# A change to a kernel

A Trainium2 kernel in raw Bass. Each change is traced through the code before it is run; then its result is given, and at the end why.

## The inputs

From the reference program:

~~~python
D_MODEL = 1024
BATCH = 1
SEQ = 256
DEPTH = 2
CHUNK = 64
N_BRANCH = 4
W_BRANCH = 512
LRU_HEADS = 8
LRU_BLOCK = W_BRANCH // LRU_HEADS
LRU_CONV = 4
LRU_C = 8.0
SWA_HEADS = 8
SWA_KV_HEADS = 2
SWA_HEAD_DIM = W_BRANCH // SWA_HEADS
SWA_WINDOW = 128
SWA_PREV_CHUNKS = SWA_WINDOW // CHUNK - 1
ROPE_THETA = 10000.0
MLSTM_HEADS = 4
MLSTM_HEAD_DIM = W_BRANCH // MLSTM_HEADS
CONV_WIDTH = 31
D_FF = 2816
FFN_RESIDUAL = 0.5
PLE_DIM = 256
N_NORMS = 4
LN_EPS = 1e-5
DEEPNORM_ALPHA = (2 * DEPTH) ** 0.25
DEEPNORM_BETA = (8 * DEPTH) ** -0.25
MASK_VALUE = -1e30
_COLS = (W_BRANCH, W_BRANCH,
         SWA_HEADS * SWA_HEAD_DIM, SWA_KV_HEADS * SWA_HEAD_DIM, SWA_KV_HEADS * SWA_HEAD_DIM,
         W_BRANCH, W_BRANCH, W_BRANCH, W_BRANCH, MLSTM_HEADS, MLSTM_HEADS,
         W_BRANCH, W_BRANCH,
         N_BRANCH * D_MODEL)
SPLIT_POINTS = tuple(int(c) for c in np.cumsum(_COLS)[:-1])
N_IN = int(sum(_COLS))
MLSTM_F_COL = SPLIT_POINTS[9]
~~~

The reference program's inputs, by name, type and shape:

~~~text
x: float32 [1, 256, 1024]
p: float32 [2, 1, 256, 256]
ln_g: float32 [2, 4, 1024]
ln_b: float32 [2, 4, 1024]
ffn_w_in: float32 [2, 2, 1024, 5632]
ffn_w_out: float32 [2, 2, 2816, 1024]
w_in: float32 [2, 1024, 8968]
b_in: float32 [2, 8968]
conv_w: float32 [2, 4, 512]
conv_b: float32 [2, 512]
w_rg: float32 [2, 2, 8, 64, 64]
b_rg: float32 [2, 2, 512]
lru_lambda: float32 [2, 512]
sinks: float32 [2, 8]
dw_w: float32 [2, 31, 512]
dw_b: float32 [2, 512]
cln_g: float32 [2, 512]
cln_b: float32 [2, 512]
w_br: float32 [2, 4, 512, 1024]
w_out: float32 [2, 1024, 1024]
ple_w: float32 [2, 256, 1024]
ple_gate_w: float32 [2, 1024, 1024]
ple_gate_b: float32 [2, 1024]
~~~

## The kernel

This version passes the check below. Parts that the changes do not touch are left out, as marked.

~~~python
from contextlib import ExitStack
import numpy as np
import concourse.bass as bass
from concourse import mybir
F32 = mybir.dt.float32
F32R = mybir.dt.float32r
ALU = mybir.AluOpType
ACT = mybir.ActivationFunctionType
AX_X = mybir.AxisListType.X
P = 128
DEPTH = 2
T = 256
TT = T // P
D = 1024
KD = D // P
DFF = 2816
NFF = DFF // 256
W = 512
KW = W // P
NB = 4
L = 64
NCH = T // L
PAD = L
TAPS = 31
LTAPS = 4
HEADS_C = 4
ALPHA = float((2 * DEPTH) ** 0.25)
# ... lines 28 to 51 left out
PC_DB, PC_CG, PC_CLB = 104, 108, 112
ROWS0 = 116
PC_DW = 116
PC_G = PC_DW + TAPS * KW
PC_B = PC_G + 32
PCN = PC_B + 32
# ... lines 58 to 79 left out
def build(nc, x, p, ln_g, ln_b, ffn_w_in, ffn_w_out, w_in, b_in, conv_w, conv_b, w_rg, b_rg,
# ... lines 81 to 83 left out
    with ctx:
        def sb(name, shape, dt=F32):
            return ctx.enter_context(nc.sbuf_tensor(name, shape, dt))
        def sem(name):
            return ctx.enter_context(nc.semaphore(name))
# ... lines 89 to 91 left out
        xtok = sb("xtok", [P, TT, D])
        big = sb("big", [P, 2176])
        r = big[:, 0:TT * D].rearrange("p (t d) -> p t d", t=TT)
        g_bc = sb("g_bc", [P, D])
        b_bc = sb("b_bc", [P, D])
        wide = sb("wide", [P, 2080])
        xT = wide[:, 0:KD * T].rearrange("p (k t) -> p k t", k=KD)
        xhi = sb("xhi", [P, KD, PAD + T], F32R)
        xlo = sb("xlo", [P, KD, PAD + T], F32R)
# ... lines 101 to 104 left out
        S = sb("S", [P, 8, 1024])
        kc = sb("kc", [P, K_N])
        pc = sb("pc", [P, DEPTH, PCN])
# ... lines 108 to 110 left out
        cvb = sb("cvb", [P, W])
# ... lines 112 to 116 left out
        rstd = sb("rstd", [P, TT])
        stats = sb("stats", [P, TT, 2, 6])
        mv = sb("mv", [P, TT, 2])
        lam4 = sb("lam4", [P, DEPTH, KW])
# ... lines 121 to 129 left out
        axp = wide[:, 0:KW * (T + LTAPS - 1)].rearrange("p (m t) -> p m t", m=KW)
        vext = wide[:, 1040:1040 + 1032].rearrange("p (s h e) -> p s h e", s=2, h=4)
        merged = xT
# ... lines 133 to 135 left out
        E1 = b_bc[:, 0:512].rearrange("p (h t) -> p h t", h=4)
# ... lines 137 to 140 left out
        kr = S[:, 3, 0:2 * (PAD + T)].rearrange("p (m t) -> p m t", m=2)
# ... lines 142 to 147 left out
        ps = ctx.enter_context(nc.psum_tensor("ps", [P, 8, 512], F32))
# ... lines 149 to 187 left out
        gb_in = sem("gb_in")
        gelu_made = sem("gelu_made")
        glu_made = sem("glu_made")
        h_made = sem("h_made")
        hc_T = sem("hc_T")
        hc_made = sem("hc_made")
        hhi_made = sem("hhi_made")
# ... lines 195 to 201 stand in the diff
        lay_in = sem("lay_in")
        mean_done = sem("mean_done")
        mhi_made = sem("mhi_made")
        mlo_made = sem("mlo_made")
        num_done = sem("num_done")
        om_made = sem("om_made")
# ... lines 208 to 231 left out
        rows_in = [sem(f"rows_in{l}") for l in range(DEPTH)]
# ... lines 233 to 240 left out
        u_made = sem("u_made")
        var_made = sem("var_made")
        vec_step = sem("vec_step")
        vw_made = sem("vw_made")
        whi_made = sem("whi_made")
        wlo_made = sem("wlo_made")
# ... lines 247 to 253 stand in the diff
        z_made = sem("z_made")
        zs_made = sem("zs_made")
        phi = bhi[:, 0, 0:2, :]
        plo = blo[:, 0, 0:2, :]
        block = ctx.enter_context(nc.Block())
        @block.sync
        def _(sp):
            def chunk(c, src, shape, j=0):
                slot = c % RING
                if not (isinstance(j, int) and c < RING):
                    sp.wait_ge(wlo_made, RING * j + (c - RING + 1))
# ... lines 265 to 270 left out
                for u in range(2):
                    a = (slice(None), slice(None), u) if len(shape) == 3 else \
                        (slice(None), slice(u * shape[0] // 2, (u + 1) * shape[0] // 2))
                    sp.dma_start(dst[a], src[a]).then_inc(raw_full[slot], 16)
            def tiles(w, k0, kn, c0, cn):
                return w.rearrange("(k p) n -> p k n", p=P)[:, k0:k0 + kn, c0:c0 + cn]
            def ffn(c0, l, f):
# ... lines 278 to 286 left out
                with sp.Fori(1, NFF - 1) as j:
# ... lines 288 to 291 left out
            for t in range(TT):
                sp.dma_start(xtok[:, t, :], x[0, P * t:P * t + P, :]).then_inc(x_in, 16)
            sp.dma_start(kc[:, K_ID:K_ID + P], consts[:, K_ID:K_ID + P]).then_inc(ident_in, 16)
            for l in range(DEPTH):
                base = l * CHUNKS
                ffn(base + AT_FFN1, l, 0)
                for g, off in enumerate(GROUPS):
                    for kk in range(2):
# ... lines 300 to 302 left out
                        else:
                            chunk(c, tiles(w_in[l], 4 * kk, 4, off, W), (4, W))
                c = base + AT_STEP
                for n in ORDER:
                    for hf_ in range(2):
                        for kk in range(2):
                            chunk(c, tiles(w_in[l], 4 * kk, 4, GATES + n * D + hf_ * W, W), (4, W))
                            c += 1
                        chunk(c, tiles(w_br[l, n], 0, 4, hf_ * W, W), (4, W))
                        c += 1
                for kk in range(2):
                    for cg in range(2):
                        chunk(c, tiles(w_out[l], 4 * kk, 4, cg * W, W), (4, W))
                        c += 1
                ffn(base + AT_FFN2, l, 1)
                chunk(base + AT_PW, tiles(ple_w[l], 0, 2, 0, D), (2, D))
                c = base + AT_PG
                for kk in range(2):
# ... lines 321 to 330 stand in the diff
        def _(pool):
            step = [0]
            def link(ins):
                step[0] += 1
                ins.then_inc(pool_step, 1)
                pool.wait_ge(pool_step, step[0])
            def load_gb(l, i):
                for dst, src in ((g_bc, ln_g), (b_bc, ln_b)):
                    pool.dma_start(dst[:, :], src[l, i:i + 1, :].to_broadcast([P, D])).then_inc(gb_in, 16)
            def load_layer(l):
# ... lines 341 to 348 left out
                pool.dma_start(cvb[:, :], b_in[l:l + 1, C_V:C_V + W].to_broadcast([P, W])).then_inc(lay_in, 16)
                pool.dma_start(bvb[:, :], b_in[l:l + 1, B_V:B_V + P].to_broadcast([P, P])).then_inc(lay_in, 16)
                pool.dma_start(snk[:, :], sinks[l:l + 1, :].to_broadcast([P, 8])).then_inc(lay_in, 16)
            def convolution(l):
# ... lines 353 to 355 left out
                for k in range(TAPS):
                    if k == 0:
                        for m in range(n):
                            ins = nc.gpsimd.tensor_scalar(yc[:, m, :], gl[:, m, 0:T], pc[:, l, PC_DW + m:PC_DW + m + 1],
                                                          pc[:, l, PC_DB + m:PC_DB + m + 1], ALU.mult, ALU.add)
                    else:
                        prod = g_bc[:, 0:n * T].rearrange("p (m t) -> p m t", m=n)
                        for m in range(n):
                            w = PC_DW + KW * k + m
                            ins = nc.gpsimd.tensor_scalar(prod[:, m, :], gl[:, m, k:k + T], pc[:, l, w:w + 1], 0.0,
                                                          ALU.mult, ALU.add)
                        link(ins)
                        ins = nc.gpsimd.tensor_tensor(yc[:, 0:n, :], yc[:, 0:n, :], prod, ALU.add)
# ... lines 369 to 371 left out
            nc.gpsimd.memset(xhi[:, :, 0:PAD].bitcast(F32), 0.0)
            nc.gpsimd.memset(xlo[:, :, 0:PAD].bitcast(F32), 0.0)
            nc.gpsimd.memset(half[:, :], -0.5)
            nc.gpsimd.memset(ones_d[:, :], 1.0 / W)
            link(nc.gpsimd.memset(wbd[:, :, :], 0.0))
            for l in range(DEPTH):
# ... lines 378 to 399 left out
            for l in range(DEPTH):
                for i in range(4):
                    nn = 4 * l + i
                    for t in range(TT):
                        pool.wait_ge(var_made, 2 * nn + t + 1)
                        link(nc.gpsimd.tensor_scalar(rstd[:, t:t + 1], mv[:, t, 1:2], EPS, None, ALU.add))
                        nc.gpsimd.tensor_tensor(rstd[:, t:t + 1], rstd[:, t:t + 1], half[:, 0:1],
                                                ALU.pow).then_inc(rstd_made, 1)
                    if i == 1:
# ... lines 409 to 424 stand in the diff
                        load_gb((nn + 1) // 4, (nn + 1) % 4)
                    if i == 1:
                        if l + 1 < DEPTH:
                            load_layer(l + 1)
        @block.scalar
        def _(act):
            made = [0]
            step = [0]
            def link(ins):
                step[0] += 1
                ins.then_inc(act_step, 1)
                act.wait_ge(act_step, step[0])
            def hi(c, j=0, kv=False):
# ... lines 438 to 441 left out
                if kv:
                    src = raw[:, slot, 0:1024].rearrange("p (k n) -> p k n", k=4)
                    dst = whi[:, slot, 0:1536].rearrange("p (k n) -> p k n", k=4)
                    for h in range(2):
                        for u in range(2):
                            nc.scalar.copy(dst[:, :, 128 * h + 64 * u:128 * h + 64 * u + 64],
                                           src[:, :, 64 * h:64 * h + 64])
                    nc.scalar.copy(dst[:, :, 256:384], src[:, :, 128:256]).then_inc(whi_made, 1)
                else:
                    nc.scalar.copy(whi[:, slot, :], raw[:, slot, :]).then_inc(whi_made, 1)
            def his(upto, kv=()):
                while made[0] < min(upto, DEPTH * CHUNKS):
                    hi(made[0], kv=made[0] in kv)
                    made[0] += 1
            def ffn(c0, n0, middle=None):
                def group(n, c, par, j=0):
# ... lines 458 to 462 left out
                    nc.scalar.copy(hhi[:, par, :, :], hf[:, :, :]).then_inc(hhi_made, 1)
# ... lines 464 to 466 left out
                if middle is not None:
                    middle()
                with act.Fori(0, (NFF - 1) // 2) as j:
                    for u in range(2):
                        hi(c + 3 * u, 2 * j)
                        hi(c + 3 * u + 1, 2 * j)
# ... lines 473 to 491 stand in the diff
                                               func, bias=pc[:, l, col + m:col + m + 1])
                ins.then_inc(signal, 1)
            def flat(bank, n):
                return ps[:, bank:bank + n, :].rearrange("p a b -> p (a b)")
            his(1)
            split_x(0)
            for l in range(DEPTH):
                base = l * CHUNKS
                kv = (base + AT_STEP - 2, base + AT_STEP - 1)
                ffn(base + AT_FFN1, 2 * l * NFF)
# ... lines 502 to 508 stand in the diff
                def group(g):
                    his(base + AT_IN + 2 * g + 4, kv)
                    act.wait_ge(chunk_used, base + AT_IN + 2 * g + 2)
                    his(base + AT_IN + 2 * g + 5, kv)
                group(0)
                evac(l, sg, ACT.Sigmoid, bias_col(D_G), 0, sgd_made)
# ... lines 515 to 517 left out
                evac(l, axp[:, :, LTAPS - 1:], ACT.Identity, bias_col(A_X), 0, ax_made)
                act.wait_ge(f_abs, l + 1)
                nc.scalar.activation(S[0:4, 7, 768:1024], S[0:4, 7, 512:768], ACT.Exp, scale=-1.0).then_inc(f_exp, 1)
# ... lines 521 to 524 left out
                evac(l, s4(6), ACT.Identity, bias_col(C_Q), 0, cq_made)
# ... lines 526 to 530 left out
                for m in range(KW):
                    nc.scalar.activation(s4(5)[:, m, :], s4(3)[:, m, :], ACT.Exp, scale=lam4[:, l, m:m + 1])
                for m in range(KW):
                    ins = nc.scalar.activation(s4(0)[:, m, :], s4(3)[:, m, :], ACT.Tanh, scale=lam4[:, l, m:m + 1])
                ins.then_inc(a_made, 1)
                group(5)
                evac(l, s4(7), ACT.Identity, bias_col(C_K), 2, ck_made)
                act.wait_ge(om_made, l + 1)
                nc.scalar.activation(S[:, 0, :], S[:, 3, :], ACT.Sqrt, scale=-1.0).then_inc(om_sqrt, 1)
                act.wait_ge(e_arg, l + 1)
                nc.scalar.activation(S[:, 1, :], S[:, 1, :], ACT.Exp, scale=-1.0)
                nc.scalar.activation(b_bc[:, 0:512], b_bc[:, 0:512], ACT.Exp, scale=-1.0).then_inc(e_made, 1)
                nc.scalar.activation(emm[:, :, :], acol[:, 2:4, :], ACT.Exp, scale=-1.0).then_inc(emm_made, 1)
                group(6)
                act.wait_ge(bA_made, l + 1)
                nc.scalar.copy(bhi[:, 0, :, :], s4(5)).then_inc(bhi_made, 1)
# ... lines 547 to 550 left out
                evac(l, qraw, ACT.Identity, bias_col(B_Q), 0, bq_made)
                group(9)
                evac(l, qraw[:, 4:6, :], ACT.Identity, PC_K2, 2, bk_made, tiles=2)
                for s in range(8):
                    n = ORDER[s // 2]
                    if s == 4:
                        act.wait_ge(chunk_used, base + AT_STEP + 3 * s)
                        act.wait_ge(bD_made, l + 1)
                        nc.scalar.copy(bhi[:, 1, :, :], s4(1)).then_inc(bhi_made, 1)
                    his(base + AT_STEP + 3 * s + 4)
                    if s == 0:
                        act.wait_ge(bC_made, l + 1)
                        nc.scalar.copy(bhi[:, 1, :, :], s4(3)).then_inc(bhi_made, 1)
# ... lines 564 to 567 left out
                    evac(l, sg, ACT.Sigmoid, bias_col(GATES + n * D + (s % 2) * W), 0, sig_made)
                    if s == 1:
                        act.wait_ge(s_done, l + 1)
                        for pr in range(2):
                            ins = nc.scalar.activation(S[:, 6 + pr, :], flat(4 + 2 * pr, 2), ACT.Identity, scale=0.125)
# ... lines 573 to 579 left out
                    if s == 3:
# ... lines 581 to 583 left out
                        for m in range(KW):
                            ins = nc.scalar.activation(s4(1)[:, m, :], yc[:, m, :], ACT.Silu,
                                                       scale=pc[:, l, PC_CG + m:PC_CG + m + 1],
                                                       bias=pc[:, l, PC_CLB + m:PC_CLB + m + 1])
                        ins.then_inc(bD_made, 1)
                    if s == 4:
                        act.wait_ge(p_T, l + 1)
                        for pr in range(2):
                            ins = nc.scalar.copy(S[:, 4 + pr, :], flat(4 + 2 * pr, 2))
                        ins.then_inc(pt_made, 1)
                    if s == 5:
                        act.wait_ge(bB_made, l + 1)
                        nc.scalar.copy(bhi[:, 0, :, :], s4(2)).then_inc(bhi_made, 1)
                for h in range(2):
                    act.wait_ge(prod_made, 8 * l + 7 + h)
# ... lines 599 to 611 stand in the diff
                    z = S[:, 5 + t, W * c:W * c + W]
                    nc.scalar.activation(z, z, ACT.Sigmoid).then_inc(zs_made, 1)
                    if a == 0:
                        his(base + CHUNKS + 1)
                    if a == 2:
# ... lines 617 to 623 stand in the diff
            step = [0]
            def link(ins):
                step[0] += 1
                ins.then_inc(vec_step, 1)
                dve.wait_ge(vec_step, step[0])
            def lo(c, j=0, kv=False):
                slot = c % RING
                dve.wait_ge(whi_made, c + 1 + RING * j)
                if kv:
# ... lines 633 to 635 left out
                    for a, b, w in [(0, 0, 64), (64, 0, 64), (128, 64, 64), (192, 64, 64), (256, 128, 128)]:
                        ins = nc.vector.tensor_tensor(dst[:, :, a:a + w], src[:, :, b:b + w],
                                                      high[:, :, a:a + w].bitcast(F32), ALU.subtract)
                    ins.then_inc(wlo_made, 1)
                else:
                    nc.vector.tensor_tensor(wlo[:, slot, :], raw[:, slot, :], whi[:, slot, :].bitcast(F32),
                                            ALU.subtract).then_inc(wlo_made, 1)
            def los(upto, kv=()):
                while made[0] < min(upto, DEPTH * CHUNKS):
                    lo(made[0], kv=made[0] in kv)
                    made[0] += 1
            def ffn(c0, n0, middle=None):
                def group(n, par):
# ... lines 649 to 655 left out
                    nc.vector.tensor_tensor(hlo[:, par, :, :], hf[:, :, :], hhi[:, par, :, :].bitcast(F32),
                                            ALU.subtract).then_inc(hlo_made, 1)
                los(c0 + 4)
                c = made[0]
                group(n0, 0)
                if middle is not None:
                    middle()
                with dve.Fori(0, (NFF - 1) // 2) as j:
                    for u in range(2):
                        lo(c + 3 * u, 2 * j)
                        lo(c + 3 * u + 1, 2 * j)
# ... lines 667 to 689 stand in the diff
                nn = 4 * l + i
# ... lines 691 to 703 stand in the diff
                    if c == 1:
                        link(ins)
                        nc.vector.bn_aggr(mv[:, t, :], stats[:, t, :, :].rearrange("p a b -> p (a b)")).then_inc(var_made, 1)
                    if a == 2:
                        normalise(0)
# ... lines 709 to 715 stand in the diff
            def ffn_quarters(n, last_chunk):
                def make(a, t, c):
                    if a < 3:
                        dve.wait_ge(down_done, 3 * n + a + 1)
                    else:
                        dve.wait_ge(chunk_used, last_chunk + 1)
                    residual(t, c, ps[:, 4 + 2 * t + c, :])
                return [(t, c, lambda a=a, t=t, c=c: make(a, t, c)) for a, (t, c) in enumerate(BY_TOKENS)]
            def log1p(t, s, e, q, pl, between=None):
                link(nc.vector.tensor_scalar(s, e, 2.0, None, ALU.add))
# ... lines 726 to 729 left out
                if between is not None:
                    between()
                for k in (13, 11, 9, 7, 5, 3):
                    link(nc.vector.scalar_tensor_tensor(pl, pl, 1.0 / k, q, ALU.add, ALU.mult))
                link(nc.vector.scalar_tensor_tensor(t, pl, 1.0, s, ALU.add, ALU.mult))
            def conv_taps(l, k0, k1):
                m = KW - 1
                for k in range(k0, k1):
                    w = pc[:, l, PC_DW + KW * k + m:PC_DW + KW * k + m + 1]
                    src = gl[:, m, k:k + T]
                    if k == 0:
                        ins = nc.vector.tensor_scalar(yc[:, m, :], src, w, pc[:, l, PC_DB + m:PC_DB + m + 1],
                                                      ALU.mult, ALU.add)
                    else:
                        ins = nc.vector.scalar_tensor_tensor(yc[:, m, :], src, w, yc[:, m, :], ALU.mult, ALU.add)
# ... lines 745 to 748 left out
            def branch_low(slot, src, count):
                dve.wait_ge(bhi_made, count)
                nc.vector.tensor_tensor(blo[:, slot, :, :], src, bhi[:, slot, :, :].bitcast(F32),
                                        ALU.subtract).then_inc(blo_made, 1)
            def merged_low(l, h):
                dve.wait_ge(mhi_made, 2 * l + h + 1)
                nc.vector.tensor_tensor(xlo[:, 4 * h:4 * h + 4, PAD:PAD + T], merged[:, 4 * h:4 * h + 4, :],
                                        xhi[:, 4 * h:4 * h + 4, PAD:PAD + T].bitcast(F32),
                                        ALU.subtract).then_inc(mlo_made, 1)
                los(l * CHUNKS + AT_OUT + 2 + h)
            def parameters():
                for l in range(DEPTH):
                    dve.wait_ge(prow_T, l + 1)
                    nc.vector.tensor_copy(pc[:, l, 0:ROWS0], ps[:, 2 + l, 0:ROWS0])
                    nc.vector.tensor_copy(pc[:, l, ROWS0:PC_G], ps[:, 2 + l, P:P + TAPS * KW])
                    nc.vector.tensor_copy(pc[:, l, PC_G:PCN], ps[:, 2 + l, 2 * P:2 * P + 64]).then_inc(pc_made, 1)
            def decay_arguments():
                dve.wait_ge(pc_made, DEPTH)
                for l in range(DEPTH):
                    lam = pc[:, l, PC_LAM:PC_LAM + 4]
# ... lines 769 to 771 left out
                    if l + 1 < DEPTH:
                        link(ins)
                    else:
                        ins.then_inc(lam_abs, 1)
            def recurrence_rates():
                dve.wait_ge(lam_exp, 1)
                log1p(spt[:, 4, :], spt[:, 2, :], spt[:, 1, :], spt[:, 3, :], spt[:, 4, :])
                link(nc.vector.tensor_scalar(spt[:, 4, :], spt[:, 4, :], 2.0, None, ALU.mult))
                link(nc.vector.tensor_tensor(spt[:, 4, :], spt[:, 4, :], spt[:, 5, :], ALU.add))
# ... lines 781 to 787 stand in the diff
                ffn(base + AT_FFN1, 2 * l * NFF)
                los(base + AT_IN + 1)
                if l == 0:
                    parameters()
                norm(l, 0, ffn_quarters(2 * l, base + AT_IN - 1), base + AT_IN + 2)
                if l == 0:
                    decay_arguments()
                def group(g):
                    los(base + AT_IN + 2 * g + 4, kv)
                    dve.wait_ge(chunk_used, base + AT_IN + 2 * g + 2)
# ... lines 798 to 804 stand in the diff
                if l == 0:
                    recurrence_rates()
                los(base + AT_IN + 4, kv)
                rw = [S[0:4, 7, 256 * k:256 * k + 256] for k in range(4)]
                rt = [S[0:4, 6, 256 * k:256 * k + 256] for k in range(4)]
                group(1)
                dve.wait_ge(sgd_made, l + 1)
                for m in range(KW):
                    ins = nc.vector.scalar_tensor_tensor(
                        gl[:, m, TAPS - 1:], ps[:, 2 + m // 2, 256 * (m % 2):256 * (m % 2) + 256],
                        pc[:, l, bias_col(D_A) + m:bias_col(D_A) + m + 1], sg[:, m, :], ALU.add, ALU.mult)
# ... lines 816 to 820 left out
                nc.vector.tensor_scalar(rw[0], ps[0:4, 7, 0:256], bif[:, 0:1], None, ALU.add)
                link(nc.vector.tensor_scalar(rw[1], ps[0:4, 7, 256:512], bif[:, 1:2], None, ALU.add))
# ... lines 823 to 828 left out
                link(nc.vector.scalar_tensor_tensor(rw[1], rt[3], -2.0, rw[1], ALU.mult, ALU.add))
                link(nc.vector.tensor_tensor_scan(rt[0], kc[0:4, K_ONE:K_ONE + T], rw[1], 0.0, ALU.mult, ALU.add))
                link(nc.vector.tensor_tensor(rows[:, 0, :], rw[0], rt[0], ALU.subtract))
                link(nc.vector.tensor_tensor_scan(rows[:, 1, :], rows[:, 0, :], rows[:, 0, :], 0.0, ALU.max, ALU.max))
                nc.vector.tensor_tensor(rows[:, 2, :], rows[:, 1, :], rt[0], ALU.add).then_inc(rows_made, 1)
                group(3)
                dve.wait_ge(ax_made, l + 1)
                for k in range(LTAPS):
                    for m in range(KW):
                        u = s4(1)[:, m, :]
                        w = pc[:, l, PC_CW + KW * k + m:PC_CW + KW * k + m + 1]
                        if k == 0:
                            ins = nc.vector.tensor_scalar(u, axp[:, m, 0:T], w, pc[:, l, PC_CB + m:PC_CB + m + 1],
                                                          ALU.mult, ALU.add)
                        else:
                            ins = nc.vector.scalar_tensor_tensor(u, axp[:, m, k:k + T], w, u, ALU.mult, ALU.add)
# ... lines 845 to 854 left out
                nc.vector.scalar_tensor_tensor(S[:, 3, :], S[:, 3, :], 1.0, S[:, 0, :], ALU.add,
# ... lines 856 to 858 left out
                for h in range(4):
                    mt = ps[:, 5 + h // 2, 256 * (h % 2):256 * (h % 2) + 256]
                    nc.vector.tensor_scalar(E0[:, h, :], mt, acol[:, 0, h:h + 1], 0.0, ALU.subtract, ALU.max)
                    ins = nc.vector.tensor_scalar(E1[:, h, :], mt[:, P:T], acol[:, 1, h:h + 1], 0.0,
                                                  ALU.subtract, ALU.max)
                ins.then_inc(e_arg, 1)
                group(6)
                for t in range(TT):
                    ins = nc.vector.tensor_tensor(
                        vext[:, t, :, 0:P], ps[:, t, :].rearrange("p (h e) -> p h e", h=4),
                        cvb[:, :].rearrange("p (h e) -> p h e", h=4), ALU.add)
# ... lines 870 to 872 left out
                for m in range(KW):
                    ins = nc.vector.tensor_tensor_scan(s4(3)[:, m, :], s4(5)[:, m, :], s4(4)[:, m, :], 0.0,
                                                       ALU.mult, ALU.add)
# ... lines 876 to 907 left out
                nc.vector.tensor_tensor(vw[:, :, :], ps[:, 3, :].rearrange("p (c e) -> p c e", c=NCH),
                                        bvb[:, :].unsqueeze(1).to_broadcast([P, NCH, P]), ALU.add).then_inc(vw_made, 1)
                for s in range(8):
# ... lines 911 to 913 left out
                    if s == 0:
# ... lines 915 to 926 left out
                        nc.vector.memset(kr[:, :, 0:PAD], 0.0)
                        link(nc.vector.tensor_tensor(qraw, qraw, cos.to_broadcast([P, 6, T]), ALU.mult))
                        for g in range(2):
                            a, b = (q[:, 2 * g:2 * g + 2, :].rearrange("p h (c q) -> p c h q", c=NCH) for q in (qraw, qrot))
                            nc.vector.tensor_tensor(qr[:, g], a, b, ALU.add)
                        nc.vector.tensor_tensor(kr[:, :, PAD:], qraw[:, 4:6, :], qrot[:, 4:6, :], ALU.add).then_inc(rope_made, 1)
                    if s == 2:
# ... lines 934 to 946 left out
                        nc.vector.tensor_tensor(soft[:, 2, :], sk[:, :], soft[:, 1, :], ALU.subtract)
                        pf = S[:, 6:8, :].rearrange("p a (h j) -> p (a h) j", h=8)
                        nc.vector.tensor_tensor(pf, pf, soft[:, 1, :].unsqueeze(2).to_broadcast([P, 16, P]),
                                                ALU.subtract).then_inc(p_arg, 1)
# ... lines 951 to 954 left out
                        nc.vector.tensor_tensor(yc, yc, ps[:, 4, 0:256].unsqueeze(1).to_broadcast([P, KW, T]),
                                                ALU.subtract).then_inc(d_made, 1)
                    if s == 3:
                        dve.wait_ge(p_exp, l + 1)
                        link(nc.vector.tensor_reduce(soft[:, 0, :], pf, AX_X, ALU.add))
                        link(nc.vector.tensor_tensor(soft[:, 0, :], soft[:, 0, :], soft[:, 3, :], ALU.add))
# ... lines 961 to 965 left out
                        nc.vector.tensor_scalar(S[:, 1, 0:256], ps[:, 5, 0:256], EPS, None, ALU.add).then_inc(dvar_made, 1)
# ... lines 967 to 984 left out
                    else:
                        dve.wait_ge(prod_made, 8 * l + s)
                        link(nc.vector.tensor_tensor(S[:, 3, :], br, S[:, 0, :], ALU.mult))
                        nc.vector.tensor_tensor(half_m, half_m, S[:, 3, :], ALU.add).then_inc(prod_made, 1)
# ... lines 989 to 998 left out
                def embed():
# ... lines 1000 to 1003 left out
                    nc.vector.tensor_tensor(plo, pT.rearrange("p (k t) -> p k t", k=2), phi.bitcast(F32),
                                            ALU.subtract).then_inc(plo_made, 1)
# ... lines 1006 to 1010 left out
                def gate(a):
# ... lines 1012 to 1016 left out
                    nc.vector.tensor_tensor(S[:, 5 + t, W * c:W * c + W], ps[:, 2 + 2 * t + c, :],
                                            S[:, 4, W * c:W * c + W], ALU.add).then_inc(z_made, 1)
                def embedded(a, t, c):
                    if a == 0:
                        gate(0)
                    if a < 3:
                        gate(a + 1)
                    if a == 0:
                        los(base + CHUNKS + 1)
                    e = S[:, 5 + t, W * c:W * c + W]
                    dve.wait_ge(zs_made, 4 * l + a + 1)
                    link(nc.vector.tensor_tensor(e, e, ps[:, 6 * t + c, :], ALU.mult))
# ... lines 1029 to 1040 stand in the diff
            def mm3(dst, a_hi, a_lo, b_hi, b_lo, start, stop):
                nc.tensor.matmul(dst, a_hi, b_hi, start=start, stop=False, skip_group_check=True)
                nc.tensor.matmul(dst, a_hi, b_lo, start=False, stop=False, skip_group_check=True)
                return nc.tensor.matmul(dst, a_lo, b_hi, start=False, stop=stop, skip_group_check=True)
            def weights(c, k, n):
                slot = c % RING
                return [w[:, slot, 0:k * n].rearrange("p (k n) -> p k n", k=k) for w in (whi, wlo)]
# ... lines 1048 to 1051 left out
            def x_high(n, k):
                pe.wait_ge(xhi_made, 4 * n + k // 2 + 1)
            def fresh_chunk(c, kk, n, cols, banks, first, last, signal=None):
# ... lines 1055 to 1063 left out
                for m in range(4):
# ... lines 1065 to 1069 left out
                    if m == 1 and signal is not None:
                        ins.then_inc(signal, 1)
                ins.then_inc(chunk_used, 1)
            def cm_chunk(c, kk, bank, bh, bl, first=True, last=True, fresh=None):
                if fresh is not None:
                    slot = c % RING
                    fresh_chunk(c, kk, fresh, lambda w, k, m: w[:, slot, W * k + P * m:W * k + P * m + P],
# ... lines 1077 to 1080 left out
                w, v = weights(c, 4, W)
# ... lines 1082 to 1088 left out
            def tm_chunk(c, kk, kn, bank, cgs, ah, al, first, last, signal=None):
                w, v = weights(c, kn, W * len(cgs))
                for t in range(TT):
                    for i, cg in enumerate(cgs):
                        for k in range(kn):
                            ins = mm3(ps[:, bank + 2 * t + cg, :],
                                      ah(kk + k)[:, P * t:P * t + P], al(kk + k)[:, P * t:P * t + P],
                                      w[:, k, W * i:W * i + W], v[:, k, W * i:W * i + W],
                                      start=first and k == 0, stop=last and k == kn - 1)
                        if (t, cg) != (1, 1) and signal is not None:
                            ins.then_inc(signal, 1)
                ins.then_inc(chunk_used, 1)
            def tm_one(c, kk, bank, cg, signal=None, fresh=None):
                chunk_ready(c)
                w, v = weights(c, 4, W)
                for t in range(TT):
                    if t == 1 and fresh is not None:
# ... lines 1106 to 1110 left out
                    if t == 0 and signal is not None:
                        ins.then_inc(signal, 1)
                ins.then_inc(chunk_used, 1)
            def ffn(c0, n0, version, middle=None, late=None):
                def gate_up(n, c, j=0, fresh=False):
                    if fresh:
                        if n > 0:
                            pe.wait_ge(h_made, 2 * n)
                        for kk in range(2):
                            slot = (c + kk) % RING
                            fresh_chunk(c + kk, kk, version,
                                        lambda w, k, m: w[:, slot, W * k + 256 * (m % 2) + P * (m // 2):
                                                          W * k + 256 * (m % 2) + P * (m // 2) + P],
# ... lines 1124 to 1147 left out
                if middle is not None:
# ... lines 1149 to 1153 left out
                        gate_up(2 * j + (n0 + 2 + u), c0 + 5 + 3 * u, 2 * j)
                        down(2 * j + (n0 + 1 + u), c0 + 7 + 3 * u, (1 + u) % 2, False, False, 2 * j)
                if late is not None:
                    late()
                gate_up(n0 + NFF - 1, c0 + 3 * (NFF - 1) - 1)
                down(n0 + NFF - 2, c0 + 3 * (NFF - 1) + 1, (NFF - 2) % 2, False, False)
                down(n0 + NFF - 1, c0 + FFN_CHUNKS - 1, (NFF - 1) % 2, False, True, signal=down_done)
# ... lines 1161 to 1168 stand in the diff
                                                  src[:, t, P * k:P * k + P], ident)
                        if t == 1 and k % 2 == 1:
                            ins.then_inc(xhat_T, 1)
            def parameters():
                for l in range(DEPTH):
                    prow = S[:, 2 + 3 * l:5 + 3 * l, 0:P]
                    pe.wait_ge(rows_in[l], 256)
# ... lines 1176 to 1180 left out
            pe.wait_ge(ident_in, 16)
            pe.wait_ge(x_in, 32)
            turn_x(0, xtok)
            for l in range(DEPTH):
                base = l * CHUNKS
                nn = 4 * l
# ... lines 1187 to 1193 stand in the diff
                    off = GROUPS[g]
                    bank = 2 * (g % 2)
                    if out_by[g] is not None:
                        pe.wait_ge(*out_by[g])
                    for kk in range(2):
                        c = base + AT_IN + 2 * g + kk
                        if off == C_V:
                            chunk_ready(c)
                            w, v = weights(c, 4, W)
                            for t in range(TT):
# ... lines 1204 to 1208 left out
                        elif off == "kv":
# ... lines 1210 to 1216 left out
                            for ch in range(NCH):
                                for k in range(4):
                                    ins = mm3(ps[:, bank + 1, P * ch:P * ch + P],
                                              xhi[:, 4 * kk + k, L * ch:L * ch + P], xlo[:, 4 * kk + k, L * ch:L * ch + P],
                                              w[:, k, 256:384], v[:, k, 256:384],
                                              start=kk == 0 and ch == 0 and k == 0, stop=kk == 1 and k == 3)
                            ins.then_inc(chunk_used, 1)
                        else:
                            cm_chunk(c, kk, bank, xh, xl, first=kk == 0, last=kk == 1,
                                     fresh=nn + 1 if g == 0 else None)
                def mm(dst, a, b, start=True, stop=True):
                    return nc.tensor.matmul(dst, a, b, start=start, stop=stop, skip_group_check=True)
                group(0)
                pe.wait_ge(lay_in, 112 * (l + 1))
                for t in range(TT):
                    for k in range(KD):
                        ins = mm(ps[:, 6, 8 * t:8 * t + 8], xT[:, k, P * t:P * t + P], wif[:, k, :],
                                 start=k == 0, stop=k == KD - 1)
                ins.then_inc(if_done, 1)
                group(1)
                pe.wait_ge(ifc_made, l + 1)
                for g in range(2):
                    for t in range(TT):
# ... lines 1240 to 1255 left out
                for t in range(TT):
# ... lines 1257 to 1274 left out
                for t in range(TT):
# ... lines 1276 to 1283 left out
                for h in range(4):
                    for t in range(TT):
# ... lines 1286 to 1345 left out
                        pe.wait_ge(vw_made, l + 1)
                    else:
                        pe.wait_ge(prod_made, 8 * l + s)
                    slot = (0, 1, 1, 0)[s // 2]
                    cm_chunk(base + AT_STEP + 3 * s + 2, 0, 2, bhi[:, slot, :, :], blo[:, slot, :, :])
                for kk in range(2):
# ... lines 1352 to 1358 stand in the diff
                        for t in range(TT):
                            ins = nc.tensor.transpose(ps[:, 2, 256 * k + P * t:256 * k + P * t + P],
                                                      S[:, 3, 256 * t + P * k:256 * t + P * k + P], ident)
                    ins.then_inc(p_turned, 1)
                ffn(base + AT_FFN2, (2 * l + 1) * NFF, nn + 2, middle=embedding_input)
                def embedding(t):
                    w, v = weights(base + AT_PW, 2, D)
                    for cg in range(2):
                        for k in range(2):
                            ins = mm3(ps[:, 6 * t + cg, :], phi[:, k, P * t:P * t + P], plo[:, k, P * t:P * t + P],
                                      w[:, k, W * cg:W * cg + W], v[:, k, W * cg:W * cg + W], start=k == 0, stop=k == 1)
                    return ins
                chunk_ready(base + AT_PW)
# ... lines 1372 to 1378 stand in the diff
                        if kk == 0:
                            x_ready(nn + 3, 2)
# ... lines 1381 to 1387 stand in the diff
def kernel(**inputs):
    import concourse.bacc as bacc
    from concourse.bass_utils import run_bass_kernel_spmd
    nc = bacc.Bacc("TRN2", target_bir_lowering=False, num_devices=1)
    arrays = {f"in_{n}": np.ascontiguousarray(inputs[n]) for n in _INS}
    arrays["in_consts"] = constants()
# ... lines 1394 to 1399 left out
~~~

## The check

Each version is built for the chip and then run in the instruction-level simulator with its race detector on. The run must end, and the outputs must be finite and agree with the reference within bounds. A version can fail by a data race, a semaphore race, a deadlock, NaN or inf, wrong values, a read of memory that it has not written, or a refusal by the build. The simulator fills memory that was never written with NaN and refuses most reads of bytes that still belong to an earlier tile. The race detector takes semaphore waits and drains, with what follows from them, as order. Queue order serves between TensorE's matmuls and transposes, except in the row-tile case below; on another engine it does not order a compute instruction's write after an earlier compute instruction's read, whatever the distance. It also counts as data races, when nothing orders them, two engines on one PSUM bank and 32-partition quadrant, reads included; two matmuls from different row tiles of one tiling mode into one bank and quadrant; and two Pool instructions in which different Q7 cores both read or both write the same 16 partitions, the cores being counted from each operand's start partition. A wait on an engine's compute instruction covers its earlier compute instructions. Most reads of SBUF or PSUM bytes last written under another tensor's name are refused, padding included.

## Change 1, to the kernel above

~~~diff
--- before.py
+++ after.py
@@ -195,7 +195,6 @@
         hlo_made = sem("hlo_made")
         if_done = sem("if_done")
         kq_done = sem("kq_done")
-        last_made = sem("last_made")
         lam_abs = sem("lam_abs")
         lam_exp = sem("lam_exp")
         lam_made = sem("lam_made")
@@ -247,7 +246,6 @@
         xT_made = sem("xT_made")
         x_in = sem("x_in")
         xhat_T = sem("xhat_T")
-        xhat_made = sem("xhat_made")
         xhi_made = sem("xhi_made")
         xlo_made = sem("xlo_made")
         xtok_made = sem("xtok_made")
@@ -321,10 +319,10 @@
                     for cg in range(2):
                         chunk(c, tiles(ple_gate_w[l], 4 * kk, 4, cg * W, W), (4, W))
                         c += 1
-            sp.wait_ge(xtok_made, 8 * DEPTH - 1)
+            sp.wait_ge(xtok_made, 16 * DEPTH - 2)
             sp.dma_start(out[0, 0:P, :], xtok[:, 0, :]).then_inc(out_done, 16)
             for h in range(2):
-                sp.wait_ge(last_made, h + 1)
+                sp.wait_ge(xtok_made, 16 * DEPTH - 1 + h)
                 sp.dma_start(out[0, P:T, W * h:W * h + W], xtok[:, 1, W * h:W * h + W]).then_inc(out_done, 16)
             sp.wait_ge(out_done, 48)
         @block.gpsimd
@@ -409,16 +407,10 @@
                         pool.dma_start(S[:, 3, 0:512].rearrange("p (t d) -> p t d", t=TT),
                                        p[l, 0].rearrange("(t p) d -> p t d", p=P)).then_inc(p_in, 16)
                         pool.dma_start(S[:, 4, :], ple_gate_b[l:l + 1, :].to_broadcast([P, D])).then_inc(pb_in, 16)
-                    pool.wait_ge(gb_in, 32 * (nn + 1))
-                    for t in range(TT if nn < 4 * DEPTH - 1 else 1):
-                        pool.wait_ge(xhat_made, 3 * nn + 2 * t + 1)
-                        link(nc.gpsimd.tensor_tensor(xtok[:, t, :], r[:, t, :], g_bc[:, :], ALU.mult))
-                        ins = nc.gpsimd.tensor_tensor(xtok[:, t, :], xtok[:, t, :], b_bc[:, :], ALU.add)
-                        ins.then_inc(xtok_made, 1)
                     if i == 0:
                         convolution(l)
                     if nn < 4 * DEPTH - 1:
-                        pool.wait_ge(xtok_made, 2 * (nn + 1))
+                        pool.wait_ge(xtok_made, 4 * (nn + 1))
                         if i == 0:
                             pool.wait_ge(conv_made, l + 1)
                             pool.wait_ge(sc_made, l + 1)
@@ -473,19 +465,13 @@
                         group(2 * j + (n0 + 1 + u), c0 + 3 + 3 * u, (1 + u) % 2, 2 * j)
                         hi(c + 3 * u + 2, 2 * j)
                 made[0] += FFN_CHUNKS - 3
-            def split_x(n, l=None, i=None):
+            def split_x(n, whole=False):
                 for b in range(4):
                     act.wait_ge(xhat_T, 4 * n + b + 1)
-                    if l is None:
-                        ins = nc.scalar.copy(xhi[:, 2 * b:2 * b + 2, PAD:PAD + T],
-                                             ps[:, 2 + b, :].rearrange("p (k t) -> p k t", k=2))
-                    else:
-                        for k in (2 * b, 2 * b + 1):
-                            g = PC_G + 8 * i + k
-                            ins = nc.scalar.activation(xhi[:, k, PAD:PAD + T],
-                                                       ps[:, 2 + b, 256 * (k % 2):256 * (k % 2) + 256], ACT.Identity,
-                                                       scale=pc[:, l, g:g + 1], bias=pc[:, l, g + 32:g + 33])
-                    ins.then_inc(xhi_made, 1)
+                    half_x = ps[:, 2 + b, :].rearrange("p (k t) -> p k t", k=2)
+                    nc.scalar.copy(xhi[:, 2 * b:2 * b + 2, PAD:PAD + T], half_x).then_inc(xhi_made, 1)
+                    if whole:
+                        nc.scalar.copy(xT[:, 2 * b:2 * b + 2, :], half_x).then_inc(xT_made, 1)
             def evac(l, dst, func, col, bank, signal, tiles=KW):
                 for m in range(tiles):
                     ins = nc.scalar.activation(dst[:, m, :], ps[:, bank + m // 2, 256 * (m % 2):256 * (m % 2) + 256],
@@ -502,7 +488,7 @@
                 his(base + AT_IN + 3)
                 if l == 0:
                     act.wait_ge(pc_made, DEPTH)
-                split_x(4 * l + 1, l, 0)
+                split_x(4 * l + 1, whole=True)
                 if l == 0:
                     act.wait_ge(lam_abs, 1)
                     nc.scalar.activation(spt[:, 1, :], spt[:, 0, :], ACT.Exp, scale=-1.0).then_inc(lam_exp, 1)
@@ -599,13 +585,13 @@
                     nc.scalar.copy(xhi[:, 4 * h:4 * h + 4, PAD:PAD + T], merged[:, 4 * h:4 * h + 4, :]).then_inc(mhi_made, 1)
                     his(base + AT_OUT + 2 + h)
                 his(base + AT_FFN2 + 3)
-                split_x(4 * l + 2, l, 1)
+                split_x(4 * l + 2)
                 def embed():
                     act.wait_ge(pT_made, l + 1)
                     nc.scalar.copy(phi, S[:, 3, 512:1024].rearrange("p (k t) -> p k t", k=2)).then_inc(phi_made, 1)
                 ffn(base + AT_FFN2, (2 * l + 1) * NFF, embed)
                 his(base + AT_PW + 3)
-                split_x(4 * l + 3, l, 2)
+                split_x(4 * l + 3)
                 his(base + CHUNKS)
                 for a, (t, c) in enumerate(BY_COLUMNS):
                     act.wait_ge(z_made, 4 * l + a + 1)
@@ -617,7 +603,7 @@
                         his(base + CHUNKS + 2)
                 if l + 1 < DEPTH:
                     his(base + CHUNKS + 3)
-                    split_x(4 * l + 4, l, 3)
+                    split_x(4 * l + 4)
         @block.vector
         def _(dve):
             made = [0]
@@ -667,23 +653,13 @@
                         group(2 * j + (n0 + 1 + u), (1 + u) % 2)
                         lo(c + 3 * u + 2, 2 * j)
                 made[0] += FFN_CHUNKS - 3
-            def make_xT(n, l=None, i=None):
-                def low(b):
-                    nc.vector.tensor_tensor(xlo[:, 2 * b:2 * b + 2, PAD:PAD + T], xT[:, 2 * b:2 * b + 2, :],
+            def make_low(n):
+                for b in range(4):
+                    dve.wait_ge(xhi_made, 4 * n + b + 1)
+                    nc.vector.tensor_tensor(xlo[:, 2 * b:2 * b + 2, PAD:PAD + T],
+                                            ps[:, 2 + b, :].rearrange("p (k t) -> p k t", k=2),
                                             xhi[:, 2 * b:2 * b + 2, PAD:PAD + T].bitcast(F32),
                                             ALU.subtract).then_inc(xlo_made, 1)
-                for b in range(4):
-                    dve.wait_ge(xhi_made, 4 * n + b + 1)
-                    if l is None:
-                        ins = nc.vector.tensor_copy(wide[:, W * b:W * b + W], ps[:, 2 + b, :])
-                    else:
-                        for k in (2 * b, 2 * b + 1):
-                            g = PC_G + 8 * i + k
-                            ins = nc.vector.tensor_scalar(xT[:, k, :], ps[:, 2 + b, 256 * (k % 2):256 * (k % 2) + 256],
-                                                          pc[:, l, g:g + 1], pc[:, l, g + 32:g + 33], ALU.mult, ALU.add)
-                    ins.then_inc(xT_made, 1)
-                    dve.wait_ge(xT_made, 4 * n + b + 1)
-                    low(b)
             def half_of(a, t, c):
                 return a[:, t, W * c:W * c + W]
             def norm(l, i, quarters, upto):
@@ -691,13 +667,18 @@
                 if nn == 0:
                     dve.wait_ge(x_in, 32)
                 else:
-                    dve.wait_ge(xtok_made, 2 * nn)
+                    dve.wait_ge(xtok_made, 4 * nn)
                 def normalise(t):
+                    dve.wait_ge(gb_in, 32 * (nn + 1))
+                    for c in range(2):
+                        ins = nc.vector.scalar_tensor_tensor(half_of(r, t, c), half_of(r, t, c), mv[:, t, 0:1],
+                                                             g_bc[:, W * c:W * c + W], ALU.subtract, ALU.mult)
+                        link(ins)
                     dve.wait_ge(rstd_made, 2 * nn + t + 1)
-                    for c in range(1 + t):
-                        part = r[:, t, :] if t == 0 else half_of(r, t, c)
-                        nc.vector.tensor_scalar(part, part, mv[:, t, 0:1], rstd[:, t:t + 1],
-                                                ALU.subtract, ALU.mult).then_inc(xhat_made, 1)
+                    for c in range(2):
+                        nc.vector.scalar_tensor_tensor(half_of(xtok, t, c), half_of(r, t, c), rstd[:, t:t + 1],
+                                                       b_bc[:, W * c:W * c + W], ALU.mult,
+                                                       ALU.add).then_inc(xtok_made, 1)
                 for a, (t, c, make) in enumerate(quarters):
                     make()
                     ins = nc.vector.bn_stats(stats[:, t, c, :], half_of(r, t, c))
@@ -709,7 +690,7 @@
                 normalise(1)
                 los(upto)
                 if nn < 4 * DEPTH - 1:
-                    make_xT(nn + 1, l, i)
+                    make_low(nn + 1)
             def residual(t, c, acc):
                 link(nc.vector.scalar_tensor_tensor(half_of(r, t, c), half_of(xtok, t, c), ALPHA, acc,
                                                     ALU.mult, ALU.add))
@@ -781,7 +762,7 @@
                 nc.vector.tensor_scalar(lam4[:, :, :].rearrange("p l m -> p (l m)"), spt[:, 4, :], -8.0, None,
                                         ALU.mult).then_inc(lam_made, 1)
             los(1)
-            make_xT(0)
+            make_low(0)
             for l in range(DEPTH):
                 base = l * CHUNKS
                 kv = (base + AT_STEP - 2, base + AT_STEP - 1)
@@ -798,7 +779,7 @@
                 los(base + AT_IN + 3, kv)
                 dve.wait_ge(if_done, l + 1)
                 nc.vector.tensor_copy(ifc[:, :], ps[:, 6, 0:16]).then_inc(ifc_made, 1)
-                dve.wait_ge(xtok_made, 2 * (4 * l + 1))
+                dve.wait_ge(xtok_made, 4 * (4 * l + 1))
                 nc.vector.memset(gl[:, :, 0:TAPS - 1], 0.0)
                 nc.vector.memset(axp[:, :, 0:LTAPS - 1], 0.0)
                 nc.vector.memset(vext[:, :, :, P:P + 1], 1.0).then_inc(pads_made, 1)
@@ -1029,12 +1010,6 @@
                     residual(t, c, e)
                 norm(l, 3, [(t, c, lambda a=a, t=t, c=c: embedded(a, t, c)) for a, (t, c) in enumerate(BY_COLUMNS)],
                      base + CHUNKS + 2)
-            dve.wait_ge(gb_in, 32 * 4 * DEPTH)
-            for c in range(2):
-                dve.wait_ge(xhat_made, 12 * DEPTH - 1 + c)
-                link(nc.vector.tensor_tensor(half_of(xtok, 1, c), half_of(r, 1, c), g_bc[:, W * c:W * c + W], ALU.mult))
-                nc.vector.tensor_tensor(half_of(xtok, 1, c), half_of(xtok, 1, c), b_bc[:, W * c:W * c + W],
-                                        ALU.add).then_inc(last_made, 1)
         @block.tensor
         def _(pe):
             xh, xl = xhi[:, :, PAD:PAD + T], xlo[:, :, PAD:PAD + T]
@@ -1161,8 +1136,8 @@
             def turn_x(n, src):
                 for t in range(TT):
                     for k in range(KD):
-                        if n > 0 and (k == 0 or t == 1 and k == 4):
-                            pe.wait_ge(xhat_made, 3 * (n - 1) + 1 + t + (k > 0))
+                        if n > 0 and k % 4 == 0:
+                            pe.wait_ge(xtok_made, 4 * (n - 1) + 2 * t + 1 + k // 4)
                         if n > 0 and n % 4 == 0 and t == 0 and k == 4:
                             pe.wait_ge(z_made, n)
                         ins = nc.tensor.transpose(ps[:, 2 + k // 2, 256 * (k % 2) + P * t:256 * (k % 2) + P * t + P],
@@ -1187,7 +1162,7 @@
                 ffn(base + AT_FFN1, 2 * l * NFF, nn, late=parameters if l == 0 else None)
                 if l == 0:
                     pe.wait_ge(pc_made, DEPTH)
-                turn_x(nn + 1, r)
+                turn_x(nn + 1, xtok)
                 out_by = [None, None, (sgd_made, l + 1), (glu_made, l + 1), (ax_made, l + 1), (gelu_made, l + 1),
                           (cq_made, l + 1), (ck_made, l + 1), (cv_made, l + 1), (co_made, l + 1)]
                 def group(g):
@@ -1352,7 +1327,7 @@
                     pe.wait_ge(mlo_made, 2 * l + kk + 1)
                     for cg in range(2):
                         tm_one(base + AT_OUT + 2 * kk + cg, kk, 4, cg, mix_done if kk == 1 else None)
-                turn_x(nn + 2, r)
+                turn_x(nn + 2, xtok)
                 def embedding_input():
                     pe.wait_ge(p_in, 16 * (l + 1))
                     for k in range(2):
@@ -1372,7 +1347,7 @@
                 pe.wait_ge(plo_made, l + 1)
                 pe.wait_ge(h_made, 2 * (2 * l + 2) * NFF)
                 embedding(0)
-                turn_x(nn + 3, r)
+                turn_x(nn + 3, xtok)
                 embedding(1).then_inc(chunk_used, 1)
                 for kk in range(2):
                     for cg in range(2):
@@ -1381,7 +1356,7 @@
                         tm_one(base + AT_PG + 2 * kk + cg, kk, 2, cg, pg_done if kk == 1 else None,
                                fresh=(nn + 3, 4 + 2 * cg) if kk == 0 else None)
                 if l + 1 < DEPTH:
-                    turn_x(nn + 4, r)
+                    turn_x(nn + 4, xtok)
 _INS = ["x", "p", "ln_g", "ln_b", "ffn_w_in", "ffn_w_out", "w_in", "b_in", "conv_w", "conv_b", "w_rg",
         "b_rg", "lru_lambda", "sinks", "dw_w", "dw_b", "cln_g", "cln_b", "w_br", "w_out", "ple_w",
         "ple_gate_w", "ple_gate_b"]
~~~

### Trace

1. The diff in order, without judgement.
- Semaphores `last_made` and `xhat_made` go; `xT_made` stays.
- SP: output waits become `xtok_made` 16*DEPTH-2, then 16*DEPTH-1+h.
- Pool: the gain and bias pass over `r` into `xtok` goes, with its `gb_in` and `xhat_made` waits; the later wait is now `xtok_made` 4*(nn+1).
- ACT: `split_x` copies banks 2 to 5 into `xhi` and, with `whole=True` (n = 4l+1), copies the same bank again into `xT`, raising `xT_made`.
- DVE: `make_xT` becomes `make_low`, which reads banks 2 to 5 and `xhi` and writes `xlo`.
- DVE: `normalise` now multiplies by `g_bc` into `r`, then scales by `rstd`, adds `b_bc`, writes `xtok` and raises `xtok_made` four times per norm.
- DVE: the pad wait becomes 4*(4l+1); the tail with `last_made` goes.
- PE: `turn_x` waits on `xtok_made` and transposes `xtok`.

2. Counts of `xtok_made`. Each norm has two tokens times two halves, so 4 increments, and 8 norms give 32. SP waits for 30 (28 from seven norms plus both halves of token 0), then 31 and 32. The order of increments is (0,0), (0,1), (1,0), (1,1), all from DVE. Transposes for n=1 wait for 1 and 2 at t=0, then 3 and 4 at t=1; for n=8 none is called. For n=5 they wait for 17 to 20. These agree.

3. Can the new waits form a cycle? `normalise` needs `gb_in` 32*(nn+1). Pool issues `load_gb` for norm nn+1 after `xtok_made` 4*(nn+1), raised by norm nn alone. At i == 0 Pool also waits for `conv_made` and `sc_made` of the same layer, which come before norm 1. `rstd_made` needs `var_made` only. No cycle appears in the printed lines.

4. Algebra of the norm: ((r - mean) * g) * rstd + b is the same quantity as before. `turn_x` now transposes finished values, so dropping scale and bias in `split_x` matches. The first op is linked before the second reads `r`. Operands are all SBUF, and the `[P, 1]` scalars `mv` and `rstd` are fp32; legal for VectorE.

5. `g_bc` is also Pool's product buffer in `convolution`. Does Pool overwrite it while DVE still reads it? The start of that routine (lines 353 to 355) is left out, so its wait is not visible. The taps read `gl`, which DVE makes after norm 0, so any wait on the finished `gl` would cover the reads. Not counted as a fault. `b_bc` as `E1` is written by DVE itself after the `ifc` and group waits, well past `normalise`.

6. `xtok` lifetime. `residual` reads `half_of(xtok, t, c)` under `link`, so the later write in `normalise` has a wait behind it. PE reads `xtok` in `turn_x(nn + 1, xtok)`; the following norm writes it only after `mix_done` or `chunk_used` from later PE work. That closes the write after read.

7. Now the second ACT copy, at n=1, b=0. ACT issues:
`nc.scalar.copy(xhi[:, 2 * b:2 * b + 2, PAD:PAD + T], half_x).then_inc(xhi_made, 1)`, which takes `xhi_made` from 4 to 5, and then
`nc.scalar.copy(xT[:, 2 * b:2 * b + 2, :], half_x).then_inc(xT_made, 1)`.
Both read `ps[:, 2, :]`, bank 2, all four quadrants.
DVE in `make_low(1)` issues `dve.wait_ge(xhi_made, 4 * n + b + 1)`, that is 5, and then the subtract, whose first input is `ps[:, 2 + b, :]`, again bank 2.
Is anything ordering this read against ACT's second read? The wait is met by the first copy, and a completion covers no later ACT instruction. `xT_made` is no longer awaited by DVE: its wait, `dve.wait_ge(xT_made, 4 * n + b + 1)`, went with `make_xT`. In the other direction ACT waits only for `xhat_T`, which PE raises. So ACT and DVE can read bank 2 together. The Trainium skill's PSUM page says that any two of the three engines on one bank and quadrant collide, ScalarE reading with VectorE reading included, and the check counts it as a data race. In a simulated schedule the copy follows the signal directly, just as DVE is released.

8. Same place, b=1 to 3: `xhi_made` 6, 7, 8 release DVE on banks 3, 4, 5 while the ACT copies of those banks to `xT` remain unordered. For n=5 the thresholds are 21 to 24 with the same shape. For n=0, 2, 3, 4, 6 and 7 `whole` is false, ACT reads each bank once before its signal, and DVE is ordered after it.

9. Who orders PE's read of `xT`? After `group(0)` PE has `pe.wait_ge(lay_in, 112 * (l + 1))` and then `mm(ps[:, 6, 8 * t:8 * t + 8], xT[:, k, ...], wif[:, k, :], ...)` for k to 7. Formerly `xlo_made` came after `xT_made` on DVE. Now an `xlo_made` of 8 implies only `xhi_made` 8, whose ACT copy precedes the `xT` copy for b=3. Copies b=0 to 2 are covered as earlier instructions; k = 6 and 7 are not. The weight chunks of group 0 were prepared by `his(base + AT_IN + 3)` before `split_x`, so `wlo_made` gives nothing later, and `lay_in` comes from Pool DMAs. The bodies of `x_ready` and `fresh_chunk` are left out, but they serve every n; a wait there on `xT_made` at 4n-like values would now hang, since only 4 increments per layer remain. On the printed lines this is a second race, on SBUF.

10. Is the ACT write to `xT` safe against older users of `wide` in layer 1? `merged` was read by ACT itself and by DVE, whose `mlo_made` PE awaited before later transposes raised `xhat_T`. ACT waits on that, which orders it.

11. Weighing. The bank conflict of step 7 comes first, at norm 0 of layer 0, and lacks an order on every schedule; the unordered `xT` read of step 9 follows shortly. Counts, algebra and waits elsewhere hold. The forecast is a reported data race on PSUM banks 2 to 5 between ACT's `xT` copy and DVE's subtract.

Verdict before the run: it fails with a data race (chance of passing: 4 in 100).

### Result

The version failed with a data race.

~~~text
RaceCondition: Single-core race (core 0)
READ(mv) without proper synchronization with prior op WRITE(mv) which is DVE instruction #91, but this READ is only synchronized with DVE instructions through #90.
Prior Instruction I-2394 : DVE BNStatsAggregate wait:S[vec_step]>=8 out=[dt.float32@mv_set+2:[[4, 128], [1, 2]]] in=[dt.float32@stats_set+12:[[24, 128], [1, 12]]]  update:S[var_made]++1
Current Instruction I-2396 : DVE TensorScalarPtr wait:S[gb_in]>=32 out=[dt.float32@big_set+1024:[[2176, 128], [1, 512]]] in=[dt.float32@big_set+1024:[[2176, 128], [1, 512]], dt.float32@mv_set+2:[[4, 128], [1, 1]], dt.float32@g_bc_set:[[1024, 128], [1, 512]]] op0=AluOpType.subtract reverse0=False op1=AluOpType.mult reverse1=False apply_transpose=False is_tensor_scalar_addr=False is_scalar_tensor_tensor=True is_tensor_tensor_scan=False negate_second_output=False  update:S[vec_step]++1
~~~

## Trying a fix

The message concerns `mv`, not the banks of step 7. I-2394 is `bn_aggr` for t=1, DVE #91, raising `var_made`; I-2396 is the first op of `normalise(1)`, reading `mv_set+2` after a wait on `gb_in` only. Formerly `rstd_made` came first, and Pool raised it after `var_made`; the change moved the read ahead of it. The read needs `var_made` at 2*nn+t+1, which also covers `normalise(0)` under `BY_COLUMNS`, where aggregation directly precedes it. Steps 7 to 9 still stand behind this: ACT's `xT` copy follows the signal that releases DVE onto the same bank, and PE's `xT` read lacks its order. Copying `xT` before `xhi` puts that copy under every wait on `xhi_made`, so one reordering serves both, where an `xT_made` wait would be needed on each reader.

~~~diff
--- before.py
+++ after.py
@@ -470,7 +470,7 @@
                     act.wait_ge(xhat_T, 4 * n + b + 1)
                     half_x = ps[:, 2 + b, :].rearrange("p (k t) -> p k t", k=2)
-                    nc.scalar.copy(xhi[:, 2 * b:2 * b + 2, PAD:PAD + T], half_x).then_inc(xhi_made, 1)
                     if whole:
                         nc.scalar.copy(xT[:, 2 * b:2 * b + 2, :], half_x).then_inc(xT_made, 1)
+                    nc.scalar.copy(xhi[:, 2 * b:2 * b + 2, PAD:PAD + T], half_x).then_inc(xhi_made, 1)
             def evac(l, dst, func, col, bank, signal, tiles=KW):
                 for m in range(tiles):
@@ -671,4 +671,5 @@
                 def normalise(t):
                     dve.wait_ge(gb_in, 32 * (nn + 1))
+                    dve.wait_ge(var_made, 2 * nn + t + 1)
                     for c in range(2):
                         ins = nc.vector.scalar_tensor_tensor(half_of(r, t, c), half_of(r, t, c), mv[:, t, 0:1],
~~~

DVE's wait on its own `var_made` counts two aggregations per norm, so 2*nn+t+1 is reached before each `normalise(t)` in both quarter orders, without a cycle. With `xT` copied first, `xhi_made` covers both ACT reads, and `xlo_made` carries the `xT` write on to PE. No count changes. The remaining risk is in left-out lines: a PE wait on `xT_made`, or an ordering that Pool's removed pass used to supply, for instance before `convolution` reuses `g_bc`. Chance of passing: 77 in 100.

The patched version passed the check.

The run confirms the patch as a whole for the simulator, not on a chip; neither hunk was tested alone. The wait on `var_made` cures the reported fault. The reordering keeps ACT's `xT` copy of a bank ahead of DVE's subtract on that same bank, at n=1 and 5. The claim that an `xT_made` wait "would be needed on each reader" is false: one in `make_low` would reach PE through `xlo_made`. The `BY_COLUMNS` order and PE's wait on `xlo_made` were guesses at left-out lines.

## Why change 1 failed

The deciding rule is the Trainium skill's VectorE page: its DRAIN does not make a same-engine read after write safe, and a `[P,1]` statistic from `tensor_reduce` used as the next op's scalar was measured stale in every trial. A chip would very likely be harmed; `bn_aggr` itself is not in that measurement. In norm 0 token 0 escapes: its aggregate comes at a=1, and the `link` in `residual` for the a=2 quarter waits past it.

The trace in hindsight. The forecast was right, but by a wrong cause: steps 7 and 9 decided it and the reported pair is in neither. Step 4 checked the `link` on `r` and the type of `mv`, not who orders the read of `mv`. Step 11 is false in "The bank conflict of step 7 comes first": `normalise(1)` precedes `make_low(1)` in norm 0. It is also false in "waits elsewhere hold": the `mv` read has only `gb_in`.

Steps 7 and 9 remain likely races. In the patched version `xhi_made` follows both ACT reads of a bank, which removes the conflict of step 7; that PE is ordered after the `xT` copy rests on left-out waits. Steps 5 and 9 rested partly on left-out lines; the passing run settles step 5's `g_bc` doubt for the simulator.

To carry over. When a fused rewrite moves a cross-engine wait below a new first operation, list every operand that operation reads, `[P, 1]` scalars included. Check that a wait covers the last write of each, even a write by the same Vector engine.
